# Interleaving the first k and z projection halves, and moving the rotary angle computation, with its buffers, later in the layer

A Trainium2 kernel in raw Bass, reviewed for correctness before it was run.

## The reference

~~~python
import math
import jax
import jax.numpy as jnp
from jax import lax
import numpy as np
D_MODEL = 1024
BATCH = 1
SEQ = 256
DEPTH = 2
CHUNK = 64
Q_BLOCK = 128
NORM_EPS = 1e-6
MAX_STREAM_OFFSET = 4096
GDN_HEADS = 8
GDN_DK = 128
GDN_DV = 128
CONV_WIDTH = 4
GDN_QKV = 2 * GDN_HEADS * GDN_DK + GDN_HEADS * GDN_DV
GDN_Z = GDN_HEADS * GDN_DV
MLA_HEADS = 8
MLA_Q_LORA = 384
MLA_KV_LORA = 256
MLA_NOPE = 128
MLA_ROPE = 64
MLA_V = 128
MLA_QK_DIM = MLA_NOPE + MLA_ROPE
ROPE_BASE = 10000.0
D_FF = 4 * D_MODEL
N_BRANCHES = 2
PROJ_SIZES = (GDN_QKV, GDN_Z, GDN_HEADS, GDN_HEADS, MLA_Q_LORA, MLA_KV_LORA, MLA_ROPE, N_BRANCHES * D_MODEL)
PROJ_WIDTH = GDN_QKV + GDN_Z + 2 * GDN_HEADS + MLA_Q_LORA + MLA_KV_LORA + MLA_ROPE + N_BRANCHES * D_MODEL
kernel_name = "hybrid_gdn_mla_sandwich_trunk"
def _rms_norm(x, w):
    xf = x.astype(jnp.float32)
    y = xf * lax.rsqrt(jnp.mean(xf * xf, axis=-1, keepdims=True) + NORM_EPS)
    return (y * w.astype(jnp.float32)).astype(x.dtype)
def _l2_norm(x):
    return x * lax.rsqrt(jnp.sum(x * x, axis=-1, keepdims=True) + NORM_EPS)
def _split_cols(t, sizes):
    outs, start = [], 0
    for s in sizes:
        outs.append(t[..., start:start + s])
        start += s
    return outs
def _causal_conv(x, w):
    s = x.shape[1]
    xp = jnp.pad(x, ((0, 0), (CONV_WIDTH - 1, 0), (0, 0)))
    out = xp[:, 0:s] * w[0]
    for j in range(1, CONV_WIDTH):
        out = out + xp[:, j:j + s] * w[j]
    return out
def _rope(x, cos, sin):
    half = x.shape[-1] // 2
    x1, x2 = x[..., :half], x[..., half:]
    return jnp.concatenate([x1 * cos - x2 * sin, x2 * cos + x1 * sin], axis=-1)
def _gated_delta_rule(q, k, v, g, beta):
    out_dtype = v.dtype
    q, k, v, g, beta = (t.astype(jnp.float32) for t in (q, k, v, g, beta))
    b, s, h, dk = q.shape
    dv = v.shape[-1]
    n = s // CHUNK
    q = q * dk ** -0.5
    to_chunks = lambda t: t.reshape(b, n, CHUNK, h, t.shape[-1]).transpose(0, 3, 1, 2, 4)
    q, k, v = to_chunks(q), to_chunks(k), to_chunks(v)
    g = g.reshape(b, n, CHUNK, h).transpose(0, 3, 1, 2)
    beta = beta.reshape(b, n, CHUNK, h).transpose(0, 3, 1, 2)
    gc = jnp.cumsum(g, axis=-1)
    idx = jnp.arange(CHUNK)
    incl = idx[:, None] >= idx[None, :]
    strict = idx[:, None] > idx[None, :]
    decay = jnp.exp(jnp.where(incl, gc[..., :, None] - gc[..., None, :], -jnp.inf))
    kb = k * beta[..., None]
    vb = v * beta[..., None]
    kk = jnp.einsum('bhncd,bhnmd->bhncm', kb, k) * decay
    lower = jnp.where(strict, kk, 0.0) + jnp.eye(CHUNK, dtype=kk.dtype)
    rhs = jnp.concatenate([vb, kb * jnp.exp(gc)[..., None]], axis=-1)
    sol = lax.linalg.triangular_solve(lower, rhs, left_side=True, lower=True, unit_diagonal=True)
    u, w = sol[..., :dv], sol[..., dv:]
    qk = jnp.einsum('bhncd,bhnmd->bhncm', q, k) * decay
    q_decay = q * jnp.exp(gc)[..., None]
    k_to_end = k * jnp.exp(gc[..., -1:] - gc)[..., None]
    g_end = jnp.exp(gc[..., -1])
    xs = tuple(jnp.moveaxis(t, 2, 0) for t in (qk, q_decay, k_to_end, u, w, g_end))
    def step(state, inp):
        qk_i, qd_i, kend_i, u_i, w_i, gend_i = inp
        v_new = u_i - jnp.einsum('bhck,bhkv->bhcv', w_i, state)
        o = jnp.einsum('bhck,bhkv->bhcv', qd_i, state) + jnp.einsum('bhcm,bhmv->bhcv', qk_i, v_new)
        state = state * gend_i[..., None, None] + jnp.einsum('bhck,bhcv->bhkv', kend_i, v_new)
        return state, o
    state0 = jnp.zeros((b, h, dk, dv), jnp.float32)
    _, o = lax.scan(step, state0, xs)
    o = o.transpose(1, 0, 3, 2, 4).reshape(b, s, h, dv)
    return o.astype(out_dtype)
def _chunk_causal_attention(q, k, v):
    b, s, h, dq = q.shape
    dv = v.shape[-1]
    nb = s // Q_BLOCK
    scale = dq ** -0.5
    k_chunk = jnp.arange(s) // CHUNK
    q_blocks = q.reshape(b, nb, Q_BLOCK, h, dq).transpose(1, 0, 2, 3, 4)
    def attend(args):
        qb, blk = args
        scores = jnp.einsum('bqhd,bkhd->bhqk', qb, k).astype(jnp.float32) * scale
        q_chunk = (blk * Q_BLOCK + jnp.arange(Q_BLOCK)) // CHUNK
        mask = k_chunk[None, :] <= q_chunk[:, None]
        p = jax.nn.softmax(jnp.where(mask, scores, -jnp.inf), axis=-1)
        return jnp.einsum('bhqk,bkhd->bqhd', p.astype(v.dtype), v)
    out = lax.map(attend, (q_blocks, jnp.arange(nb)))
    return out.transpose(1, 0, 2, 3, 4).reshape(b, s, h * dv)
def setup_inputs(seed: int = 0) -> dict:
    key = jax.random.key(seed)
    ks = jax.random.split(key, 20)
    def nrm(k, shape, fan_in):
        return jax.random.normal(k, shape, jnp.float32) * fan_in ** -0.5
    def gain(k, n):
        return 1.0 + 0.02 * jax.random.normal(k, (DEPTH, n), jnp.float32)
    x = jax.random.normal(ks[0], (BATCH, SEQ, D_MODEL), jnp.float32)
    offsets = jax.random.randint(ks[1], (BATCH, 1), 0, MAX_STREAM_OFFSET, dtype=jnp.int32)
    positions = offsets + jnp.arange(SEQ, dtype=jnp.int32)[None, :]
    w_in = nrm(ks[2], (DEPTH, D_MODEL, PROJ_WIDTH), D_MODEL)
    conv_w = nrm(ks[3], (DEPTH, CONV_WIDTH, GDN_QKV), CONV_WIDTH)
    A_log = jnp.log(jax.random.uniform(ks[4], (DEPTH, GDN_HEADS), jnp.float32, 1.0, 16.0))
    dt = jnp.exp(jax.random.uniform(ks[5], (DEPTH, GDN_HEADS), jnp.float32, math.log(1e-3), math.log(1e-1)))
    dt_bias = dt + jnp.log(-jnp.expm1(-dt))
    gdn_norm_w = gain(ks[6], GDN_DV)
    q_a_norm_w = gain(ks[7], MLA_Q_LORA)
    w_uq = nrm(ks[8], (DEPTH, MLA_Q_LORA, MLA_HEADS * MLA_QK_DIM), MLA_Q_LORA)
    kv_a_norm_w = gain(ks[9], MLA_KV_LORA)
    w_ukv = nrm(ks[10], (DEPTH, MLA_KV_LORA, MLA_HEADS * (MLA_NOPE + MLA_V)), MLA_KV_LORA)
    w_branch_a = nrm(ks[11], (DEPTH, GDN_HEADS * GDN_DV, D_MODEL), GDN_HEADS * GDN_DV)
    w_branch_b = nrm(ks[12], (DEPTH, MLA_HEADS * MLA_V, D_MODEL), MLA_HEADS * MLA_V)
    w_out = nrm(ks[13], (DEPTH, D_MODEL, D_MODEL), D_MODEL)
    pre_mix_norm_w = gain(ks[14], D_MODEL)
    post_mix_norm_w = gain(ks[15], D_MODEL)
    pre_ffn_norm_w = gain(ks[16], D_MODEL)
    post_ffn_norm_w = gain(ks[17], D_MODEL)
    w_ff1 = nrm(ks[18], (DEPTH, D_MODEL, D_FF), D_MODEL)
    w_ff2 = nrm(ks[19], (DEPTH, D_FF, D_MODEL), D_FF)
    return {"x": x, "positions": positions, "w_in": w_in, "conv_w": conv_w, "A_log": A_log,
            "dt_bias": dt_bias, "gdn_norm_w": gdn_norm_w, "q_a_norm_w": q_a_norm_w, "w_uq": w_uq,
            "kv_a_norm_w": kv_a_norm_w, "w_ukv": w_ukv, "w_branch_a": w_branch_a, "w_branch_b": w_branch_b,
            "w_out": w_out, "pre_mix_norm_w": pre_mix_norm_w, "post_mix_norm_w": post_mix_norm_w,
            "pre_ffn_norm_w": pre_ffn_norm_w, "post_ffn_norm_w": post_ffn_norm_w, "w_ff1": w_ff1, "w_ff2": w_ff2}
def reference(x, positions, w_in, conv_w, A_log, dt_bias, gdn_norm_w, q_a_norm_w, w_uq, kv_a_norm_w, w_ukv,
              w_branch_a, w_branch_b, w_out, pre_mix_norm_w, post_mix_norm_w, pre_ffn_norm_w, post_ffn_norm_w,
              w_ff1, w_ff2):
    b, s, _ = x.shape
    inv_freq = ROPE_BASE ** (-jnp.arange(0, MLA_ROPE, 2, dtype=jnp.float32) / MLA_ROPE)
    ang = positions.astype(jnp.float32)[..., None] * inv_freq
    cos, sin = jnp.cos(ang).astype(x.dtype), jnp.sin(ang).astype(x.dtype)
    for l in range(DEPTH):
        u = _rms_norm(x, pre_mix_norm_w[l])
        proj = u @ w_in[l]
        qkv_a, z_a, a_a, b_a, cq, ckv, k_rope, gate_logits = _split_cols(proj, PROJ_SIZES)
        qkv_a = jax.nn.silu(_causal_conv(qkv_a, conv_w[l]))
        q_a, k_a, v_a = _split_cols(qkv_a, (GDN_HEADS * GDN_DK, GDN_HEADS * GDN_DK, GDN_HEADS * GDN_DV))
        q_a = _l2_norm(q_a.reshape(b, s, GDN_HEADS, GDN_DK).astype(jnp.float32))
        k_a = _l2_norm(k_a.reshape(b, s, GDN_HEADS, GDN_DK).astype(jnp.float32))
        v_a = v_a.reshape(b, s, GDN_HEADS, GDN_DV)
        g_a = -jnp.exp(A_log[l].astype(jnp.float32)) * jax.nn.softplus(
            a_a.astype(jnp.float32) + dt_bias[l].astype(jnp.float32))
        beta_a = jax.nn.sigmoid(b_a.astype(jnp.float32))
        o_a = _gated_delta_rule(q_a, k_a, v_a, g_a, beta_a)
        o_a = _rms_norm(o_a, gdn_norm_w[l]) * jax.nn.silu(z_a.reshape(b, s, GDN_HEADS, GDN_DV))
        y_a = o_a.reshape(b, s, GDN_HEADS * GDN_DV) @ w_branch_a[l]
        q_b = (_rms_norm(cq, q_a_norm_w[l]) @ w_uq[l]).reshape(b, s, MLA_HEADS, MLA_QK_DIM)
        q_b = jnp.concatenate([q_b[..., :MLA_NOPE], _rope(q_b[..., MLA_NOPE:], cos[:, :, None, :], sin[:, :, None, :])], axis=-1)
        kv_b = (_rms_norm(ckv, kv_a_norm_w[l]) @ w_ukv[l]).reshape(b, s, MLA_HEADS, MLA_NOPE + MLA_V)
        k_nope, v_b = kv_b[..., :MLA_NOPE], kv_b[..., MLA_NOPE:]
        k_pe = jnp.broadcast_to(_rope(k_rope, cos, sin)[:, :, None, :], (b, s, MLA_HEADS, MLA_ROPE))
        k_b = jnp.concatenate([k_nope, k_pe], axis=-1)
        y_b = _chunk_causal_attention(q_b, k_b, v_b) @ w_branch_b[l]
        gates = jax.nn.sigmoid(gate_logits.reshape(b, s, N_BRANCHES, D_MODEL))
        h = gates[:, :, 0] * y_a + gates[:, :, 1] * y_b
        x = x + _rms_norm(h @ w_out[l], post_mix_norm_w[l])
        u = _rms_norm(x, pre_ffn_norm_w[l])
        f = jnp.square(jax.nn.relu(u @ w_ff1[l])) @ w_ff2[l]
        x = x + _rms_norm(f, post_ffn_norm_w[l])
    return x
_drawn_inputs = setup_inputs
def setup_inputs(seed=0):
    import zlib
    import numpy as np
    out = dict(_drawn_inputs(seed))
    spreads = {}
    factors = {'gdn_norm_w': 15.228,
     'q_a_norm_w': 8.0,
     'kv_a_norm_w': 6.715,
     'pre_ffn_norm_w': 2.968,
     'post_ffn_norm_w': 3.231}
    for name, (base, spread) in spreads.items():
        noise = np.random.default_rng([zlib.crc32(name.encode()), seed]).standard_normal(out[name].shape)
        drawn = base * np.exp(spread * noise) if base else spread * noise
        out[name] = jnp.asarray(drawn.astype(out[name].dtype))
    for name, factor in factors.items():
        out[name] = (out[name] * factor).astype(out[name].dtype)
    return out
~~~

## The kernel before

This version passed the check below.

Parts that the change does not touch are left out, as marked.

~~~python
from contextlib import ExitStack
import math
import numpy as np
import concourse.bass as bass
from concourse import mybir
F32 = mybir.dt.float32
F32R = mybir.dt.float32r
I32 = mybir.dt.int32
ALU = mybir.AluOpType
ACT = mybir.ActivationFunctionType
AX = mybir.AxisListType.X
P = 128
DEPTH, D, S = 2, 1024, 256
KD = D // P
NT = S // P
H, DK = 8, 128
ROPE, QL, KVL = 64, 384, 256
KQ, KKV = QL // P, KVL // P
EPS = 1e-6
CHUNK = 64
QKV = 3 * H * DK
FF = 4 * D
KF = FF // P
PIECE = 1024
PI_BELOW = 3.1415925
TURN = 2.0 * math.pi
TURN_TOP = 6.28125
TURN_MID = round((TURN - TURN_TOP) * 2 ** 22) / 2 ** 22
TURN_PARTS = (TURN_TOP, TURN_MID, TURN - TURN_TOP - TURN_MID)
ROUND = 1.5 * 2 ** 23
TRIG_STEPS = 24
RING = 4
QUAD = 32
PAIRS = [0, 2, 1, 3]
KK_BANK = [0, 1, 2, 0]
KS_BANK = [4, 3]
QK_BANK = [1, 3, 0, 2]
SIZES = [2, 4, 8, 16]
PRE_MIX, POST_MIX, PRE_FFN, POST_FFN, CONV = 0, KD, 2 * KD, 3 * KD, 4 * KD
QA = CONV + 4 * (QKV // P)
KVA = QA + KQ
GDN = KVA + KKV
ALOG = GDN + 1
DTB = ALOG + H
NPRM = DTB + H
C_ID, C_UT, C_NEG, C_M1, C_IQ, C_LV, C_ONE, C_PERM, C_AM, C_FREQ = 0, 128, 256, 384, 416, 448, 512, 640, 768, 1024
C_SEL = C_FREQ + 4
NCST = C_SEL + 8
def jobs_of_a_layer():
    jobs, n = [], 0
    for kind, numbers, pieces in (("lat", range(3), 2), ("k", range(1), 2), ("z", range(1), 2), ("k", range(1, 4), 2),
                                  ("z", range(1, 4), 2), ("v", range(2), 2), ("gate", range(1), 2), ("v", range(2, 4), 2),
                                  ("q", range(4), 2),
                                  ("kn", range(4), 0.5), ("vt", range(4), 0.5), ("uq", (4, 5, 0, 1, 2, 3), 1),
                                  ("gate", range(1, 8), 2), ("ya", range(4), 2), ("yb", range(4), 2),
                                  ("out", range(4), 2), ("ff1", range(16), 2), ("ff2", range(4), 8)):
        for i in numbers:
            jobs.append((kind, i, list(range(int(n), max(int(n) + 1, int(n + pieces))))))
            n += pieces
    for j, (kind, i, pieces) in enumerate(jobs):
        if kind in ("lat", "ff1") and i == 0:
            p = pieces[0]
            jobs[j] = (kind, 0, [p, p + 2])
            jobs[j + 1] = (kind, 1, [p + 1, p + 3])
    return jobs, int(n)
JOBS, NPIECE = jobs_of_a_layer()
JOB = {(kind, i): j for j, (kind, i, _) in enumerate(JOBS)}
EVAC_BY_ACT = {"v", "q", "k", "uq", "kn", "vt", "z", "gate"}
ISSUED = sorted((p, j) for j, (_, _, pieces) in enumerate(JOBS) for p in pieces)
NJOB = len(JOBS)
NACT_EVAC = sum(k in EVAC_BY_ACT for k, _, _ in JOBS)
NDVE_EVAC = NJOB - NACT_EVAC
def steps_through(n, job=False):
    if job:
        return 1 + ISSUED.index((JOBS[n][2][-1], n))
    if n < 0:
        return n + 1
    return sum(len([q for q in p if q <= n]) for _, _, p in JOBS)
NSTEP = steps_through(NJOB - 1, job=True)
def evacs_through(j):
    mine = JOBS[j][0] in EVAC_BY_ACT
    return mine, sum((k in EVAC_BY_ACT) == mine for k, _, _ in JOBS[:j + 1])
def schedule():
    o = [("xsplit", 0), ("xsplit", 1), ("sq", 0), ("sq", 1), ("sqsum", 0), ("sq", 2), ("sq", 3), ("sqsum", 1)]
    late = []
    def job(kind, i, after=None):
        o.append(("job", JOB[kind, i]))
        flush()
        if after:
            late.append((after, i))
    def half(kind, i):
        o.append(("half", JOB[kind, i]))
    def flush():
        o.extend(late)
        late.clear()
    half("lat", 0)
    half("lat", 1)
    job("lat", 0)
    job("lat", 1)
    o += [("norm", 0), ("u", 0), ("u", 1), ("u", 2), ("u", 3)]
    job("lat", 2)
    half("k", 0)
    job("k", 0)
    o += [("logits", 0), ("logits", 1)]
    half("z", 0)
    o += [("logits", 2), ("conv", 0)]
    job("z", 0)
    half("k", 1)
    o += [("gc", 0), ("selectors", 0)]
    job("k", 1)
    o += [("dt", 0), ("conv", 1)]
    half("k", 2)
    o += [("eg", 0), ("dexp", 0), ("dt", 1), ("dexp", 1)]
    job("k", 2)
    o += [("eg", 1), ("dexp", 2), ("dexp", 3), ("conv", 2), ("turn", 0)]
    half("k", 3)
    o += [("silu", 0), ("ksq", 0), ("silu", 1), ("ksq", 1)]
    job("k", 3)
    o += [("silu", 2), ("ksq", 2), ("conv", 3)]
    half("z", 1)
    o += [("ksum", 0), ("ksum", 1), ("ksc", 0), ("silu", 3), ("ksq", 3)]
    job("z", 1)
    o += [("kk", 0), ("kk", 1), ("ksum", 2), ("ksum", 3), ("ksc", 1), ("ksr", 0), ("latn", 0)]
    half("z", 2)
    o += [("kk", 2), ("kk", 3), ("turn", 1), ("x1", 0)]
    job("z", 2)
    o += [("zero", 0), ("latn", 1)]
    half("z", 3)
    job("z", 3)
    between = [(kind, part, i) for kind in "vq" for i in range(4) for part in (half, job)]
    behind = {n: [] for n in range(len(between) + 3)}
    for n in range(8):
        behind[2 * n + 2].append(("conv", 4 + n))
        behind[2 * n + 3].append(("silu", 4 + n))
    behind[0] += [("zsilu", i) for i in range(4)] + [("trig", 0)]
    behind[0].append(("latm", 0))
    behind[1] += [("latl", 0), ("latm", 1)]
    behind[2].append(("latl", 1))
    for n, at_ in enumerate((7, 9, 10, 13)):
        behind[at_].insert(0, ("vtrans", n))
    for n, at_ in enumerate((1, 3)):
        behind[at_].insert(0, ("ktrans", n))
    steps = [[(step, lv)] for lv in range(len(SIZES)) for step in ("lvP", "lvV")]
    steps += [[(step, 0)] for step in ("pairP", "pairV", "lastP", "lastV")]
    steps += [[(step, 0), (step, 1)] for step in ("t_v0", "t_st", "t_ks", "t_v1")]
    for n, (kind, part, i) in enumerate(between):
        if n == 4:
            half("gate", 0)
        o.extend(steps[n])
        if n == 4:
            job("gate", 0)
        part(kind, i)
        o.extend(behind[n])
    job("kn", 0)
    o += behind[16] + [("q2", 0)]
    job("kn", 1)
    o += [("qk", 0), ("qk", 1), ("qd", 0), ("kr", 0)]
    job("kn", 2)
    o += behind[17]
    job("kn", 3)
    o += [("q2", 1), ("q2", 2), ("q2", 3), ("lnexp", 1), ("t_o", 0)]
    job("vt", 0)
    o += [("qk", 2), ("qk", 3), ("qd", 1)]
    job("vt", 1)
    job("vt", 2)
    o.append(("t_o", 1))
    job("vt", 3)
    o.append(("osq", 0))
    for n, i in enumerate((4, 5, 0, 1, 2, 3)):
        job("uq", i)
        if i >= 4:
            late.append(("qrope", i - 4))
        if 1 <= n <= 4:
            o.append(("onrm", n - 1))
        if n < 3:
            o.append(("osq", n + 1))
    o += [("exptanh", 0), ("sc", 0), ("osplit", 0), ("osplit", 1)]
    for n in range(6):
        job("gate", 1 + n)
        if n:
            o.append(("pv", n - 1))
        else:
            o.append(("sc", 1))
        o.append(("tr", n))
        if n + 2 < 6:
            o.append(("sc", n + 2))
        if n < 2:
            o.append(("osplit", 2 + n))
    job("gate", 7)
    o += [("pv", 5), ("lnexp", 2)]
# ... lines 191 to 195 left out
    for i in range(4):
        job("out", i)
        if i in (1, 2):
            o.append(("yadd", i - 1))
    o += [("ysum", 0), ("post", 0), ("fsplit_x", 0)]
    half("ff1", 0)
    half("ff1", 1)
    for i in range(16):
        o.append(("job", JOB["ff1", i]))
        if i == 0:
            o.append(("squares", 1))
        if i == 1:
            o.append(("norm", 1))
            flush()
            half("ff1", 2)
            o.append(("rows", 0))
        flush()
        late.append(("fsplit", i))
    flush()
    for i in range(4):
        job("ff2", i)
        if i in (1, 2):
            o.append(("yadd", 1 + i))
    o += [("ysum", 1), ("post", 1)]
    return o
ORDER = schedule()
assert [n for what, n in ORDER if what == "job"] == list(range(NJOB))
def build(nc, x_in, pos_in, w_in, prm_in, cst_in, out):
    with ExitStack() as ctx:
# ... lines 225 to 233 left out
        def psum(name):
            return ctx.enter_context(nc.psum_tensor(name, [P, 512], F32))
# ... lines 236 to 254 left out
        KIB = 1024
# ... lines 256 to 267 left out
        DT = ph("DT", [P, 4, 4, P], 76)
        LT = ph("LT", [P, 4, 4, P], 60)
        XT = ph("XT", [P, 4, 4, P], 68)
        AT = DT
# ... lines 272 to 277 left out
        krb = ph("krb", [64, S], 123)
        q2 = ph("q2", [P, H, S], 32)
        latT = ph("latT", [P, 5, S], 84)
        lath = ph("lath", [P, 5, S], 89, F32R)
        latl = ph("latl", [P, 5, S], 94, F32R)
        qn = ph("qn", [P, H, S], 99)
        qr = ph("qr", [P, 4, S], 107)
        kn = ph("kn", [P, H, S], 111)
        krz = ph("krz", [P, 2, S], 84)
        gate0 = ph("gate0", [P, 2, S], 86)
        vt = ph("vt", [P, NT, H, DK], 120)
        utmp = ph("utmp", [P, KD, S], 99)
        usq = ph("usq", [P, KD, S], 107)
        Xq = ph("Xq", [P, 4, 4, QUAD], 52)
        XTq = ph("XTq", [P, 4, 4, QUAD], 54)
        PBq = ph("PBq", [P, 4, 4, QUAD], 56)
        W64 = ph("W64", [P, 4, 4, 64], 120)
        qd = ph("qd", [P, H, P], 128)
        zs = ph("zs", [P, H, S], 16)
        vn0 = ph("vn0", [P, H, DK], 52)
        st = ph("st", [P, H, DK], 56)
        vn1 = ph("vn1", [P, H, DK], 60)
        rr = ph("rr", [P, H, DK], 64)
        oT = ph("oT", [P, H, S], 24)
        oh = ph("oh", [P, H, S], 91, F32R)
        ol = ph("ol", [P, H, S], 32, F32R)
        gates = ph("gates", [P, 2, KD, S], 40)
        E = [ph(f"E{i}", [P, 512], 60 + 2 * i) for i in range(2)]
        PT = [ph(f"PT{i}", [P, 512], 64 + 2 * i) for i in range(2)]
        ah = ph("ah", [P, H, S], 68, F32R)
        al = ph("al", [P, H, S], 76, F32R)
        hA = ph("hA", [P, KD, S], 16)
        hB = [ph(f"hB{i}", [P, 512], 24 + 2 * i) for i in range(2)]
        hh = ph("hh", [P, KD, S], 99, F32R)
        hl = ph("hl", [P, KD, S], 111, F32R)
        fuh = ph("fuh", [P, KD, S], 0, F32R)
        ful = ph("ful", [P, KD, S], 8, F32R)
        yT = ph("yT", [P, KD, S], 120)
        fusq = ph("fusq", [P, KD, S], 24)
        fh = ph("fh", [P, KF, S], 16, F32R)
        fl = ph("fl", [P, KF, S], 48, F32R)
        fr = [ph(f"fr{i}", [P, 512], 80 + 2 * i) for i in range(4)]
        pos_i = ph("pos_i", [P, S], 40, I32)
        ang = ph("ang", [P, 5, S], 41)
        dense = [psum(f"dense{i}") for i in range(3)]
        sides = ctx.enter_context(nc.psum_tensor("sides", [P, 5, 512], F32))
        side = [sides[:, i, :] for i in range(5)]
        k_squares = [sq[0], sq[1], rn[0], rn[1]]
        ident = cst[:, C_ID:C_ID + P]
        upto = cst[:, C_UT:C_UT + P]
        future = cst[:, C_NEG:C_NEG + P]
        minus_below1 = cst[:, C_M1:C_M1 + QUAD]
        ident_q = cst[:, C_IQ:C_IQ + QUAD]
        ones = cst[:, C_ONE:C_ONE + P]
        perm = cst[:, C_PERM:C_PERM + P]
        amask = cst[:, C_AM:C_AM + S]
        def over_heads(ap, n):
            return ap.rearrange("p (a w) -> p a w", a=1).broadcast_to([P, n, ap.shape[1]])
        def along(ap, w):
            return ap.rearrange("p (n a) -> p n a", a=1).broadcast_to([P, ap.shape[1], w])
        def broadcast_gate(h, t):
            half, e = divmod(h, 4)
            c0 = e % 2 * S + t * P
            return sides[:, 2 * half + e // 2, c0:c0 + P]
        def broadcast_gates(half, t):
            return sides[:, 2 * half:2 * half + 2, :].rearrange("p b (e t c) -> p b e t c", e=2, t=NT)[:, :, :, t, :]
        def beta_places(ap):
            return ap.rearrange("p (t n) -> p t n", t=NT)[:, :, 8:16]
        def half_places(ap, half):
            return ap.rearrange("p (t n) -> p t n", t=NT)[:, :, 8 + 4 * half:12 + 4 * half]
        def S_(name):
            return ctx.enter_context(nc.semaphore(name))
        loaded = [S_(f"loaded{i}") for i in range(RING)]
        s_tab, s_prm, s_in, s_out = S_("s_tab"), S_("s_prm"), S_("s_in"), S_("s_out")
        s_x = [S_(f"s_x{c}") for c in range(4)]
        s_warm = S_("s_warm")
        s_sel, s_bias, s_trig, s_sin = S_("s_sel"), S_("s_bias"), S_("s_trig"), S_("s_sin")
        hi_ready, lo_ready, steps_done = S_("hi_ready"), S_("lo_ready"), S_("steps_done")
        act_evac, dve_evac = S_("act_evac"), S_("dve_evac")
        rises_per_layer = {}
        def signal(name, rises):
            s = S_(name)
            rises_per_layer[s.name] = rises
            return s
        fu_hi, fu_lo = (signal("fu_hi", 8), signal("fu_lo", 8))
        x_hi, x_lo = (signal("x_hi", 8), signal("x_lo", 8))
# ... lines 364 to 409 left out
        def conv_job(n):
            return JOB["kvq"[n // 4], n % 4]
        def heads_of(g):
            return range(4 * (g % 2), 4 * (g % 2) + 4)
        def piece_width(n):
            kind = next(k for k, _, p in JOBS if n in p)
            return KQ * 256 if kind == "uq" else PIECE
        def splits_wanted(l, what, n):
            if what == "job":
                return min(l * NPIECE + JOBS[n][2][-1] + RING, DEPTH * NPIECE)
            if what == "half":
                return l * NPIECE + JOBS[n][2][0] + RING
            if what == "u":
                return l * NPIECE + (8 if n >= 2 else 0)
# ... lines 424 to 427 left out
        for l in range(DEPTH):
            for what, n in ORDER:
                goal = max(seen, splits_wanted(l, what, n))
                splits_at.append(range(seen, goal))
                seen = goal
        assert seen == DEPTH * NPIECE
# ... lines 434 to 436 left out
        def _(sp):
            def x_part(c):
                sp.dma_start(xT[:, 2 * c:2 * c + 2, :], x_in[:, 2 * c:2 * c + 2, :]).then_inc(s_x[c], 16)
            for n in range(DEPTH * NPIECE):
# ... lines 441 to 447 left out
                if n == RING - 1:
                    sp.dma_start(cst[:, 0:C_FREQ], cst_in[:, 0:C_FREQ]).then_inc(s_in, 16)
                    sp.dma_start(pos_i[:], pos_in).then_inc(s_tab, 16)
                    sp.dma_start(cst[:, C_FREQ:NCST], cst_in[:, C_FREQ:NCST]).then_inc(s_tab, 16)
            for c in range(4):
# ... lines 453 to 457 left out
        def _(pe):
# ... lines 459 to 465 left out
                    by_act, n = evacs_through(j - 3)
                    if by_act:
                        pe.wait_ge(act_evac, l * NACT_EVAC + n)
                    else:
                        pe.wait_ge(dve_evac, l * NDVE_EVAC + n)
            def piece(l, n):
                pe.wait_ge(lo_ready, l * NPIECE + n + 1 + RING)
                return whi[n % RING], wlo[n % RING]
            def chunk_alone(o_, n, c, k0, ahi, alo, first, last):
                h_, l_ = whi[n % RING], wlo[n % RING]
                for k in range(4):
                    ws = slice(k * 256 + c * P, k * 256 + (c + 1) * P)
                    mm(o_, h_[:, ws], ahi[:, k0 + k, :], start=first and k == 0, stop=False, skip_group_check=True)
                    mm(o_, h_[:, ws], alo[:, k0 + k, :], start=False, stop=False, skip_group_check=True)
                    x_ = mm(o_, l_[:, ws], ahi[:, k0 + k, :], start=False, stop=last and k == 3, skip_group_check=True)
                return x_
            def chunk_products(bank, n, k0, kcount, cols, ahi, alo, first, last, total_k, need=None, kfrom=0):
                h_, l_ = whi[n % RING], wlo[n % RING]
                nch = cols // P
                for k in range(kfrom, kcount):
                    if need is not None:
                        need(k0 + k)
                    for c in range(nch):
                        ws = slice(k * cols + c * P, k * cols + (c + 1) * P)
                        o_ = bank[:, c * S:(c + 1) * S]
                        is_first = first and k == 0 and c == 0
                        is_last = last and k == kcount - 1 and c == nch - 1
                        mm(o_, h_[:, ws], ahi[:, k0 + k, :], start=is_first, stop=False, skip_group_check=True)
                        mm(o_, h_[:, ws], alo[:, k0 + k, :], start=False, stop=False, skip_group_check=True)
                        x_ = mm(o_, l_[:, ws], ahi[:, k0 + k, :], start=False, stop=is_last, skip_group_check=True)
                return x_
            def half(l, j):
                kind, i, pieces = JOBS[j]
                a_, b_ = {"lat": (xh, xl), "ff1": (fuh, ful)}.get(kind, (uh, ul))
                def need(k):
                    if kind == "k" and i == 0 and k % 2 == 0:
                        pe.wait_ge(u_lo, due(l, u_lo, k // 2 + 1))
                    if kind == "lat" and i == 0:
                        pe.wait_ge(x_lo, due(l, x_lo, k + 1))
                    if kind == "ff1" and i == 0:
                        pe.wait_ge(fu_lo, due(l, fu_lo, k + 1))
                n = pieces[0]
                if kind == "ff1" and i < 2 or kind == "lat" and l:
                    p0, p1 = (JOBS[JOB[kind, e]][2][0] for e in range(2))
                    b0, b1 = (dense[JOB[kind, e] % 3] for e in range(2))
                    if i == 0:
                        banks_free(l, j)
                        piece(l, p0)
                        chunk_products(b0, p0, 0, 2, 256, a_, b_, True, False, KD, need)
                        banks_free(l, j + 1)
                        piece(l, p1)
                        chunk_products(b1, p1, 0, 2, 256, a_, b_, True, False, KD)
                        chunk_products(b0, p0, 0, 4, 256, a_, b_, False, False, KD, need, 2).then_inc(steps_done, 1)
                    else:
                        chunk_products(b1, p1, 0, 4, 256, a_, b_, False, False, KD, None, 2).then_inc(steps_done, 1)
                    return
                banks_free(l, j)
                piece(l, n)
                chunk_products(dense[j % 3], n, 0, 4, 256, a_, b_, True, False, KD, need).then_inc(steps_done, 1)
            def job(l, j):
                kind, i, pieces = JOBS[j]
                bank = dense[j % 3]
                begun = ("half", j) in ORDER
                if not begun:
                    banks_free(l, j)
                if kind in ("v", "q", "k", "z", "gate", "lat"):
                    a_, b_ = (xh, xl) if kind == "lat" else (uh, ul)
                    def need(k):
                        if kind == "lat" and i == 0:
                            pe.wait_ge(x_lo, due(l, x_lo, k + 1))
                        if kind == "k" and i == 0 and k % 2 == 0:
                            pe.wait_ge(u_lo, due(l, u_lo, k // 2 + 1))
                    for h_, n in enumerate(pieces):
                        if begun and h_ == 0:
                            continue
                        piece(l, n)
                        r = chunk_products(bank, n, 4 * h_, 4, 256, a_, b_, h_ == 0, h_ == 1, KD, need)
                        r.then_inc(steps_done, 1)
                elif kind in ("out", "ff2") and i == 3:
                    w = kind == "ff2"
                    a_, b_ = (fh, fl) if w else (hh, hl)
                    for h_, n in enumerate(pieces):
                        piece(l, n)
                        if n == pieces[-1]:
                            ysum_first(l, w)
                        r = chunk_alone(bank[:, 0:S], n, 0, 4 * h_, a_, b_, h_ == 0, n == pieces[-1])
                        if n == pieces[-1]:
                            r.then_inc(y_first, 1)
                        r = chunk_alone(side[2][:, 0:S], n, 1, 4 * h_, a_, b_, h_ == 0, n == pieces[-1])
                        r.then_inc(steps_done, 1)
                elif kind in ("ya", "yb", "out"):
                    a_, b_ = {"ya": (oh, ol), "yb": (ah, al), "out": (hh, hl)}[kind]
                    if kind == "yb" and i == 0:
                        pe.wait_ge(pv_lo, due(l, pv_lo, 6))
                    def need(k):
                        if kind == "ya" and i == 0:
                            pe.wait_ge(on_lo, due(l, on_lo, k // 2 + 1))
                        if kind == "out" and i == 0:
                            pe.wait_ge(h_lo, due(l, h_lo, k // 2 + 1))
                    for h_, n in enumerate(pieces):
# ... lines 566 to 588 left out
                elif kind == "vt":
# ... lines 590 to 598 left out
                    r.then_inc(steps_done, 1)
                elif kind == "ff1":
                    def need1(k):
                        if i == 0:
                            pe.wait_ge(fu_lo, due(l, fu_lo, k + 1))
                    for h_, n in enumerate(pieces):
                        if begun and h_ == 0:
                            continue
                        piece(l, n)
# ... lines 608 to 616 left out
            def norm(l, w):
                q_ = fusq if w else usq
                pe.wait_ge(s_in, 16)
                for c in (0, 1, 4, 5) if w else (0, 1):
                    if w and c % 4 == 0:
                        pe.wait_ge(sq_sum_pool, due(l, sq_sum_pool, c // 4 + 1))
                    if not w and c == 0:
                        pe.wait_ge(sq_sum_dve, due(l, sq_sum_dve, 3))
                    r = mm(side[0][:, 0:S], ones, q_[:, c, :], start=(c == 0), stop=(c == (5 if w else 1)))
                r.then_inc(sumsq, 1)
            def rows(l, n):
                small_rows(side[4])
            def logits(l, part):
                if part:
                    return
                pe.wait_ge(dve_evac, l * NDVE_EVAC + evacs_through(JOB["lat", 2])[1])
                for t in range(NT):
                    r = mm(side[2][:, 16 * t:16 * t + 16], krx[64:80, t * P:(t + 1) * P], cst[64:80, C_ID + 64:C_ID + 80],
# ... lines 635 to 693 left out
            def ktrans(l, half):
# ... lines 695 to 701 left out
                r.then_inc(ktrans_mm, 1)
            def kk(l, n):
                g = PAIRS[n]
                pe.wait_ge(silu_done, due(l, silu_done, 2 if n < 2 else 4))
# ... lines 706 to 827 left out
            def qrope(l, i):
                if i == 0:
                    pe.wait_ge(kr_out, due(l, kr_out, 2))
                else:
                    pe.wait_ge(qr_b, due(l, qr_b, 2 * i - 1))
                pe.wait_ge(act_evac, l * NACT_EVAC + evacs_through(JOB["uq", 4 + i])[1])
                mm(side[4][:], perm, qr[:, 2 * i:2 * i + 2, :], start=True, stop=True).then_inc(qr_mm, 1)
            def sc(l, n):
                qt, hs = unit(n)
                w = P * (qt + 1)
                if n == 0:
                    pe.wait_ge(t_oo, due(l, t_oo, 2))
                    pe.wait_ge(kr_out, due(l, kr_out, 2))
                    pe.wait_ge(qr_out, due(l, qr_out, 2))
                    pe.wait_ge(act_evac, l * NACT_EVAC + evacs_through(JOB["uq", 1])[1])
                elif n == 1:
                    pe.wait_ge(act_evac, l * NACT_EVAC + evacs_through(JOB["uq", 3])[1])
                else:
                    pe.wait_ge(sm_mask, due(l, sm_mask, n - 1))
# ... lines 847 to 880 left out
            def ysum(l, w):
# ... lines 882 to 884 left out
                r.then_inc(y_mm, 1)
                if w == 0 or l + 1 < DEPTH:
                    for _n in range(7):
                        mm(side[4][:, 0:S], ones, cst[:, C_ID:C_ID + S], start=True, stop=True)
            do = dict(norm=norm, rows=rows, logits=logits, dt=dt, job=job, gc=gc, vtrans=vtrans, ksum=ksum, latn=latn, kr=kr_, ktrans=ktrans, kk=kk, qk=qk,
                      lvP=lvP, lvV=lvV, pairP=pairP, pairV=pairV, lastP=lastP, lastV=lastV, half=half, t_v0=t_v0, t_st=t_st, t_ks=t_ks, t_v1=t_v1, t_o=t_o, onrm=onrm,
                      sc=sc, tr=tr, pv=pv, ysum=ysum, qrope=qrope)
# ... lines 892 to 896 left out
        def _(act):
            A = nc.scalar.activation
# ... lines 899 to 910 left out
            def x_there(l, w, c):
                if l == 0 and w == 0:
                    act.wait_ge(s_x[c], 16)
                else:
                    act.wait_ge(x_done, due(l, x_done, 8 * w + 2 * c + 2))
            def xsplit(l, part):
                for e in (range(2), range(2, KD))[part]:
                    if l:
                        act.wait_ge(x_done, due(l, x_done, e + 1))
                    elif e % 2 == 0:
                        act.wait_ge(s_x[e // 2], 16)
                    if l == 0 and e == 0:
                        act.wait_ge(s_prm, 16)
                    A(xh[:, e, :], xT[:, e, :], ACT.Identity,
# ... lines 925 to 947 left out
            def fsplit_x(l, _):
                for c in range(KD):
                    act.wait_ge(x_done, due(l, x_done, 8 + c + 1))
                    A(fuh[:, c, :], xT[:, c, :], ACT.Identity,
                      scale=prm_all[:, l, PRE_FFN + c:PRE_FFN + c + 1]).then_inc(fu_hi, 1)
            def logits(l, part):
                if part == 0:
                    act.wait_ge(ab_z, due(l, ab_z, 2))
# ... lines 956 to 965 left out
            def job(l, j):
                kind, i, _ = JOBS[j]
                bank = dense[j % 3]
                if kind not in EVAC_BY_ACT and kind not in ("lat", "out", "ff2"):
                    return
                if kind in ("out", "ff2") and i == 3:
                    w = kind == "ff2"
                    act.wait_ge(y_add, due(l, y_add, 2 * w + 2))
# ... lines 974 to 980 left out
                if kind in ("v", "q", "k"):
# ... lines 982 to 989 left out
                    copy(cb[n % 2][:], bank[:]).then_inc(act_evac, 1)
                elif kind == "lat":
                    if i < 2:
                        A(sq_kv[:] if i == 0 else sq_q[:, 0:512], bank[:], ACT.Square).then_inc(lat_sq, 1)
# ... lines 994 to 1017 left out
            def silu(l, n):
                dst = conv_place(n)[0][:, 2 * (n % 4):2 * (n % 4) + 2, :]
                act.wait_ge(conv_mid, due(l, conv_mid, 6 * (n + 1)))
                A(dst, dst, ACT.Silu).then_inc(silu_done, 1)
            def zsilu(l, i):
                z_ = zs[:, 2 * i:2 * i + 2, :]
                act.wait_ge(act_evac, l * NACT_EVAC + evacs_through(JOB["z", i])[1])
                A(z_, z_, ACT.Silu).then_inc(z_silu, 1)
            def ksq(l, i):
# ... lines 1027 to 1039 left out
            def osq(l, i):
# ... lines 1041 to 1043 left out
                A(sq[i % 2][:], oT[:, 2 * i:2 * i + 2, :].rearrange("p c s -> p (c s)"), ACT.Square).then_inc(o_sq, 1)
            def trig(l, _):
                if l == 0:
                    act.wait_ge(s_trig, TRIG_STEPS)
                    A(cosT[:], ang[:, 0, :], ACT.Sin).then_inc(s_sin, 1)
                    A(sinT[:], ang[:, 1, :], ACT.Sin, scale=cst[:, C_FREQ + 1:C_FREQ + 2]).then_inc(s_sin, 1)
            def lnexp(l, _):
                nc.scalar.preload_act_table_set("natural_log_exp_and_others")
            def selectors(l, _):
                if l == 0:
                    act.wait_ge(s_tab, 2 * 16)
                    copy(sel[:], cst[:, C_SEL:C_SEL + 8]).then_inc(s_sel, 1)
            def eg(l, half):
                if half == 0:
                    act.wait_ge(gc_copied, due(l, gc_copied, 4))
# ... lines 1059 to 1061 left out
                A(qd[:, 4 * half:4 * half + 4, :].rearrange("p (b e) c -> p b e c", b=2), broadcast_gates(half, 1),
                  ACT.Exp).then_inc(dec_eg, 1)
            def dexp(l, n):
                g = PAIRS[n]
                act.wait_ge(dt_arg, due(l, dt_arg, n + 1))
# ... lines 1067 to 1076 left out
            def by_e(ap):
                return ap.rearrange("p g e c -> p e g c")
            def x1(l, _):
                act.wait_ge(kk_out, due(l, kk_out, 4))
                for b in range(4):
# ... lines 1082 to 1149 left out
            def fsplit(l, i):
                act.wait_ge(f_sq, due(l, f_sq, i + 1))
                copy(fh[:, 2 * i:2 * i + 2, :], fr[i % 4][:]).then_inc(f_hi, 1)
            do = dict(xsplit=xsplit, trig=trig, sq=sq_, squares=squares, norm=norm, u=u_, fsplit_x=fsplit_x, logits=logits, job=job, silu=silu, ksq=ksq, ksr=ksr, q2=q2_, osq=osq, lnexp=lnexp, latn=latn, latm=lat_scale,
                      dexp=dexp, selectors=selectors, eg=eg, zsilu=zsilu, x1=x1, pairP=pairP, pairV=pairV, lastP=lastP, lastV=lastV, t_st=t_st, t_o=t_o, onrm=onrm, osplit=osplit, sc=sc, tr=tr, pv=pv, exptanh=exptanh,
                      hsplit=hsplit, post=post, fsplit=fsplit)
            nc.scalar.preload_act_table_set("natural_log_exp_and_others")
# ... lines 1157 to 1165 left out
        def _(dve):
            V = nc.vector
            TT, TS, STT = V.tensor_tensor, V.tensor_scalar, V.scalar_tensor_tensor
# ... lines 1169 to 1207 left out
            def turn(l, part):
                if l:
                    return
                A_ = lambda i: ang[:, i, :]
                if part == 0:
                    dve.wait_ge(s_tab, 2 * 16)
                    V.tensor_copy(A_(2), pos_i[:]).then_inc(s_trig, 1)
                    dve.wait_ge(s_trig, 1)
                    TS(A_(2), A_(2), cst[:, C_FREQ:C_FREQ + 1], None, ALU.mult).then_inc(s_trig, 1)
# ... lines 1217 to 1232 left out
                TS(A_(part), A_(part), PI_BELOW, -PI_BELOW, ALU.min, ALU.max).then_inc(s_trig, 1)
            def logits(l, part):
                by_t = lambda n: sm[:, n, :].rearrange("p (t n) -> p t n", t=NT)
                over_t = lambda ap: ap.rearrange("p (a n) -> p a n", a=1).broadcast_to([P, NT, H])
# ... lines 1237 to 1260 left out
            def gc(l, _):
# ... lines 1262 to 1268 left out
                TT(gcT[QUAD:QUAD + 8, :], side[2][0:8, 128:384], f32(gcT[0:8, :]), ALU.subtract).then_inc(gc_copied, 1)
            def conv(l, n):
                dst, chunk0 = conv_place(n)
                dve.wait_ge(tap0, due(l, tap0, n + 1))
# ... lines 1273 to 1307 left out
            def lat_scale(l, n):
                a_, b_ = (2, 5) if n else (0, 2)
                dve.wait_ge(lat_r, due(l, lat_r, 2 * n + 2))
                dve.wait_ge(dve_evac, l * NDVE_EVAC + evacs_through(JOB["lat", 2 * n])[1])
                TT(latT[:, a_:b_, :], latT[:, a_:b_, :], over_heads(rl[n][:], b_ - a_), ALU.mult).then_inc(lat_norm, 1)
            def lat_low(l, n):
# ... lines 1314 to 1341 left out
            def ktrans(l, half):
                dve.wait_ge(ktrans_mm, due(l, ktrans_mm, half + 1))
                dve.wait_ge(gc_exp, due(l, gc_exp, 2))
                TT(ktok[:, 4 * half:4 * half + 4, :], heads4(side[4][:]), along(small(13, 0, 4 * half), P),
                   ALU.mult).then_inc(ktrans_out, 1)
            def kk(l, n):
                g = PAIRS[n]
                dve.wait_ge(kk_mm, due(l, kk_mm, n + 1))
# ... lines 1350 to 1355 left out
            def qk(l, n):
                g = PAIRS[n]
                dve.wait_ge(qk_mm, due(l, qk_mm, n + 1))
                TT(AT[:, g], heads4(side[QK_BANK[n]][:]), DT[:, g], ALU.mult).then_inc(qk_out, 1)
            def x1(l, _):
                def each(ap):
                    return ap.rearrange("p (a b c) -> p a b c", a=1, b=1).broadcast_to([P, 4, 4, QUAD])
# ... lines 1363 to 1429 left out
            def job(l, j):
                kind, i, _ = JOBS[j]
                bank = dense[j % 3]
                if kind in EVAC_BY_ACT:
                    return
# ... lines 1435 to 1437 left out
                if kind == "ya":
                    dve.wait_ge(act_evac, l * NACT_EVAC + evacs_through(JOB["gate", i])[1])
                    STT(hA[:, pair, :], gates[:, 0, pair, :] if i else gate0[:], 1.0, b2, ALU.add, ALU.mult).then_inc(dve_evac, 1)
                elif kind == "lat":
                    dve.wait_ge(lat_sq, due(l, lat_sq, i + 1))
                    for c in range(2 if i < 2 else 1):
# ... lines 1444 to 1449 left out
                elif kind in ("out", "ff2"):
                    w = kind == "ff2"
                    for c in range(2):
                        dve.wait_ge(y_sq, due(l, y_sq, 5 * w + (4 + c if i == 3 else i + 1)))
                        src = side[2][:, 0:S] if c and i == 3 else bank[:, c * S:(c + 1) * S]
                        x_ = TS(yT[:, 2 * i + c, :], src, col(l, (POST_FFN if w else POST_MIX) + 2 * i + c),
                                None, ALU.mult)
                    x_.then_inc(dve_evac, 1)
                elif kind == "yb":
                    dve.wait_ge(act_evac, l * NACT_EVAC + evacs_through(JOB["gate", 4 + i])[1])
                    STT(hB[i % 2][:].rearrange("p (c s) -> p c s", c=2), gates[:, 1, pair, :], 1.0, b2, ALU.add,
                        ALU.mult).then_inc(dve_evac, 1)
# ... lines 1462 to 1473 left out
            def post(l, w):
                dve.wait_ge(y_r, due(l, y_r, 2 * w + 2))
                dve.wait_ge(dve_evac, l * NDVE_EVAC + evacs_through(JOB["ff2" if w else "out", 3])[1])
                def times_norm(c0, c1):
                    cs = slice(c0, c1)
# ... lines 1479 to 1529 left out
        def _(pool):
            G = nc.gpsimd.tensor_tensor
# ... lines 1532 to 1567 left out
            def fsplit(l, i):
                pool.wait_ge(dve_evac, l * NDVE_EVAC + evacs_through(JOB["ff1", i])[1])
                G(fr[i % 4][:], fr[i % 4][:], fr[i % 4][:], ALU.mult).then_inc(f_sq, 1)
            do = dict(squares=squares, yadd=yadd, qd=qd_, zero=zero, osq=osq, osplit=osplit, fsplit=fsplit)
# ... lines 1572 to 1652 left out
def kernel(**inputs):
# ... lines 1654 to 1665 left out
    aps = [nc.dram_tensor(n, v.shape, mybir.dt.from_np(v.dtype), kind="ExternalInput").ap() for n, v in arrays.items()]
    out = nc.dram_tensor("out_t", (P, KD, S), F32, kind="ExternalOutput").ap()
# ... lines 1668 to 1672 left out
~~~

## The change

The first k job and the first z job now share the start of the layer, as the first two ff1 jobs already do. The tensor engine can work on z with the first chunks of `u` while the later chunks are still being normalised, so their pieces are renumbered alternately and their halves run as a pair. The position reduction moves out of the busy k and z phases into the v/q phase, and the sine and cosine lookups move later within the v/q phase. Their buffers move to the space that `kn` takes later.

~~~diff
--- before.py
+++ after.py
@@ -57,12 +57,12 @@
         for i in numbers:
             jobs.append((kind, i, list(range(int(n), max(int(n) + 1, int(n + pieces))))))
             n += pieces
     for j, (kind, i, pieces) in enumerate(jobs):
-        if kind in ("lat", "ff1") and i == 0:
+        if kind in ("lat", "ff1", "k") and i == 0:
             p = pieces[0]
             jobs[j] = (kind, 0, [p, p + 2])
-            jobs[j + 1] = (kind, 1, [p + 1, p + 3])
+            jobs[j + 1] = (*jobs[j + 1][:2], [p + 1, p + 3])
     return jobs, int(n)
 JOBS, NPIECE = jobs_of_a_layer()
 JOB = {(kind, i): j for j, (kind, i, _) in enumerate(JOBS)}
 EVAC_BY_ACT = {"v", "q", "k", "uq", "kn", "vt", "z", "gate"}
@@ -99,21 +99,20 @@
     job("lat", 1)
     o += [("norm", 0), ("u", 0), ("u", 1), ("u", 2), ("u", 3)]
     job("lat", 2)
     half("k", 0)
+    half("z", 0)
     job("k", 0)
-    o += [("logits", 0), ("logits", 1)]
-    half("z", 0)
-    o += [("logits", 2), ("conv", 0)]
+    o += [("logits", 0), ("logits", 1), ("logits", 2), ("conv", 0)]
     job("z", 0)
     half("k", 1)
     o += [("gc", 0), ("selectors", 0)]
     job("k", 1)
     o += [("dt", 0), ("conv", 1)]
     half("k", 2)
     o += [("eg", 0), ("dexp", 0), ("dt", 1), ("dexp", 1)]
     job("k", 2)
-    o += [("eg", 1), ("dexp", 2), ("dexp", 3), ("conv", 2), ("turn", 0)]
+    o += [("eg", 1), ("dexp", 2), ("dexp", 3), ("conv", 2)]
     half("k", 3)
     o += [("silu", 0), ("ksq", 0), ("silu", 1), ("ksq", 1)]
     job("k", 3)
     o += [("silu", 2), ("ksq", 2), ("conv", 3)]
@@ -121,9 +120,9 @@
     o += [("ksum", 0), ("ksum", 1), ("ksc", 0), ("silu", 3), ("ksq", 3)]
     job("z", 1)
     o += [("kk", 0), ("kk", 1), ("ksum", 2), ("ksum", 3), ("ksc", 1), ("ksr", 0), ("latn", 0)]
     half("z", 2)
-    o += [("kk", 2), ("kk", 3), ("turn", 1), ("x1", 0)]
+    o += [("kk", 2), ("kk", 3), ("x1", 0)]
     job("z", 2)
     o += [("zero", 0), ("latn", 1)]
     half("z", 3)
     job("z", 3)
@@ -131,12 +130,15 @@
     behind = {n: [] for n in range(len(between) + 3)}
     for n in range(8):
         behind[2 * n + 2].append(("conv", 4 + n))
         behind[2 * n + 3].append(("silu", 4 + n))
-    behind[0] += [("zsilu", i) for i in range(4)] + [("trig", 0)]
+    behind[0] += [("zsilu", i) for i in range(4)]
     behind[0].append(("latm", 0))
     behind[1] += [("latl", 0), ("latm", 1)]
     behind[2].append(("latl", 1))
+    behind[9].append(("turn", 0))
+    behind[11].append(("turn", 1))
+    behind[13].append(("trig", 0))
     for n, at_ in enumerate((7, 9, 10, 13)):
         behind[at_].insert(0, ("vtrans", n))
     for n, at_ in enumerate((1, 3)):
         behind[at_].insert(0, ("ktrans", n))
@@ -316,10 +318,10 @@
         fusq = ph("fusq", [P, KD, S], 24)
         fh = ph("fh", [P, KF, S], 16, F32R)
         fl = ph("fl", [P, KF, S], 48, F32R)
         fr = [ph(f"fr{i}", [P, 512], 80 + 2 * i) for i in range(4)]
-        pos_i = ph("pos_i", [P, S], 40, I32)
-        ang = ph("ang", [P, 5, S], 41)
+        pos_i = ph("pos_i", [P, S], 111, I32)
+        ang = ph("ang", [P, 5, S], 112)
         dense = [psum(f"dense{i}") for i in range(3)]
         sides = ctx.enter_context(nc.psum_tensor("sides", [P, 5, 512], F32))
         side = [sides[:, i, :] for i in range(5)]
         k_squares = [sq[0], sq[1], rn[0], rn[1]]
@@ -504,12 +506,13 @@
                         pe.wait_ge(x_lo, due(l, x_lo, k + 1))
                     if kind == "ff1" and i == 0:
                         pe.wait_ge(fu_lo, due(l, fu_lo, k + 1))
                 n = pieces[0]
-                if kind == "ff1" and i < 2 or kind == "lat" and l:
-                    p0, p1 = (JOBS[JOB[kind, e]][2][0] for e in range(2))
-                    b0, b1 = (dense[JOB[kind, e] % 3] for e in range(2))
-                    if i == 0:
+                if kind in ("ff1", "lat") and i < 2 and (kind == "ff1" or l) or kind in ("k", "z") and i == 0:
+                    j0 = j - (i if kind in ("ff1", "lat") else kind == "z")
+                    p0, p1 = (JOBS[j0 + e][2][0] for e in range(2))
+                    b0, b1 = (dense[(j0 + e) % 3] for e in range(2))
+                    if j == j0:
                         banks_free(l, j)
                         piece(l, p0)
                         chunk_products(b0, p0, 0, 2, 256, a_, b_, True, False, KD, need)
                         banks_free(l, j + 1)
~~~

## The check

The check is the build for the chip, then a run in the instruction-level simulator with its race detector on. The run must end, and the outputs must be finite and agree with the reference within bounds. The ways it can end:

A. it passes
B. a data race: two accesses to the same memory (SBUF, PSUM or DRAM) that nothing orders, a PSUM bank conflict among them
C. a semaphore race: a wait that different increments can meet, or an increment or clear that is not ordered with a wait and can change what the wait sees
D. deadlock or hang: instructions wait on each other for ever, whether the build finds the cycle, the simulator stops, or the run times out
E. NaN or inf turns up in an output or on the way
F. wrong values: finite, but they differ from the reference by more than the check allows
G. a read of memory that was never written or still holds another tile's data, or an access out of bounds
H. the build refuses the kernel: no space, an operand or instruction that the hardware rules do not allow, or a check of the builder such as low-precision accumulation
I. the chip stops the program with an error

## The review, before the run

**SBUF places: `pos_i` and `ang` (highest risk).** The third argument of `ph` is an offset in KiB per partition. `DT` at 76 holds 8 KiB and ends at 84, where `krz` starts; `qr` at 107 holds 4 KiB and ends at 111, where `kn` starts.

The new places are `pos_i = ph("pos_i", [P, S], 111, I32)`, covering 111–112, and `ang = ph("ang", [P, 5, S], 112)`, covering 112–117. They are free of `qr` and lie inside `kn` (111–119), which is first written at `job("kn", 0)`, after `behind[13]`.

However, `usq = ph("usq", [P, KD, S], 107)` is 8·256·4 = 8 KiB and covers 107–115. Its chunk 4 is exactly KiB 111, so `pos_i` and `usq[:, 4, :]` are the same bytes. `ang` rows 0–2 are `usq` chunks 5–7.

- Writer 1 of KiB 111 is SP's `sp.dma_start(pos_i[:], pos_in).then_inc(s_tab, 16)`. It is issued at `n == RING - 1`, within the first four weight pieces, and the change leaves it there.
- Writer 2 is ScalarE's `("sq", 2)` at the head of layer 0. With four `sq` steps over eight chunks, step 2 should fill chunks 4 and 5. Its body is not shown.
- A DVE reader follows. `norm` waits for `due(l, sq_sum_dve, 3)` and multiplies only chunks 0 and 1, so chunks 4–7 must have been folded in by `sqsum`.

Nothing visible orders these accesses. On ScalarE, `x_there` waits for `s_x[c]` in layer 0, and the first `s_tab` wait is in `selectors`, after `job("k", 1)` has begun. On SP no visible wait precedes the DMA. The `s_x` increments come from other DMAs, and sharing a queue does not order completions; the Trainium skill's DMA page says only the completion semaphore does.

Whichever write lands last, a value is damaged. If the DMA lands between `sq` and `sqsum`, integer positions replace a chunk of squares. If `sq` lands last, `turn` part 0 reads squares as positions, because it now runs in `behind[9]`, long after. At the old place, 40, nothing shown is live this early. The race detector should report DMA against ScalarE, or against DVE, before any output is compared.

**Piece numbers.** `lat` takes pieces 0–5. `k` 0 becomes [6, 8] and `z` 0 becomes [7, 9], and `jobs[j + 1][:2]` keeps the `z` kind. PE runs half k (6), half z (7), job k (8), job z (9), so `steps_done` still rises in `ISSUED` order. Host packing is not shown; it already has to follow alternating pieces for `lat` and `ff1`.

**Ring and splits.** The goals at half k, half z, job k and job z are 10, 11, 12 and 13, the same totals as before. Piece 7 is needed inside half k, and `("u", 2)` already asks for 8 splits. Piece 10 reuses the slot of piece 6, and piece 11 that of piece 7; both are finished earlier in PE order. No cycle found.

**PSUM banks.** k0 is job 3 in `dense[0]` and z0 is job 4 in `dense[1]`. `banks_free(l, j)` and `banks_free(l, j + 1)` wait for lat 0 and lat 1. Each bank gets one `start` and then only accumulation. Safe.

**u readiness.** k waits for `u_lo` 1 and 2 before the chunks that z reads in its first piece, and for 3 and 4 in job k before z's second piece. Safe.

**Branch selection.** `j0` gives 3 for both k0 and z0, still pairs `ff1` 0/1, and pairs `lat` 0/1 only for `l > 0`. Safe.

**Moved steps.** `turn` 0, `turn` 1 and `trig` keep their order. The visible steps that rotate the keys and queries, such as `qrope`, come after `behind[13]`. `logits` 2 only loses the half z step in front of it. Safe as far as shown.

Least trusted place: `pos_i` at 111, under `usq`.

A 7%, B 79%, C 1%, D 2%, E 2%, F 7%, G 1%, H 1%, I 0%

Forecast: B.

## The result

The version failed with a data race.

~~~text
RaceCondition: Single-core race (core 0)
WRITE(usq_109) without proper synchronization with prior op WRITE(pos_i_145) that updates s_tab to 16, but this WRITE only waited on s_tab >= 0. The prior op is SDMA packets on HWDGE queue of SP (qSPDynamicHW) engines 0,1,2,3,4,5,6,7,8,9,10,11,12,13,14,15 (#9 on engine 0).
Prior Instruction I-163 :  SP DMACopy out=[dt.int32@pos_i_145_set:[[256, 128], [1, 256]]] in=[dt.int32@pos_set:[[256, 128], [1, 256]]] queue=qSPDynamicHW mode=Copy oob_is_err=True cce_op=AluOpType.bypass single_packet=False ant_dge_precooked=True  update:S[s_tab]+=16
Current Instruction I-10601 : ACT Activation wait:S[s_x2]>=16 out=[dt.float32@usq_109_set+1024:[[2048, 128], [1, 512]]] in=[dt.float32@xT_49_set+1024:[[2048, 128], [1, 512]], 0, 1, 0] func=ActivationFunctionType.Square  update:S[squared]++1
~~~

## The repair

A later version passed the same check. Against the failing version:

~~~diff
--- before.py
+++ after.py
@@ -313,19 +313,19 @@
         hh = ph("hh", [P, KD, S], 99, F32R)
         hl = ph("hl", [P, KD, S], 111, F32R)
         fuh = ph("fuh", [P, KD, S], 0, F32R)
         ful = ph("ful", [P, KD, S], 8, F32R)
         yT = ph("yT", [P, KD, S], 120)
         fusq = ph("fusq", [P, KD, S], 24)
         fh = ph("fh", [P, KF, S], 16, F32R)
         fl = ph("fl", [P, KF, S], 48, F32R)
         fr = [ph(f"fr{i}", [P, 512], 80 + 2 * i) for i in range(4)]
-        pos_i = ph("pos_i", [P, S], 111, I32)
+        pos_i = ph("pos_i", [P, S], 58, I32)
         ang = ph("ang", [P, 5, S], 112)
         dense = [psum(f"dense{i}") for i in range(3)]
         sides = ctx.enter_context(nc.psum_tensor("sides", [P, 5, 512], F32))
         side = [sides[:, i, :] for i in range(5)]
         k_squares = [sq[0], sq[1], rn[0], rn[1]]
         ident = cst[:, C_ID:C_ID + P]
         upto = cst[:, C_UT:C_UT + P]
         future = cst[:, C_NEG:C_NEG + P]
         minus_below1 = cst[:, C_M1:C_M1 + QUAD]
~~~

## Why

The fault is the new address of `pos_i`. The third argument of `ph` is a KiB offset within each partition.

- `usq = ph("usq", [P, KD, S], 107)` holds 8 chunks of 256 fp32, 1 KiB each, and covers KiB 107 to 115. Chunk 4 starts at 107 + 4 = 111.
- `pos_i = ph("pos_i", [P, S], 111, I32)` holds 256 int32, 1 KiB, and covers KiB 111 to 112. It is exactly `usq` chunk 4.

The message gives the same figures. The ScalarE write starts at `usq_109_set+1024` and runs for 512 elements. 1024 / 256 is chunk 4, so it covers chunks 4 and 5, KiB 111 to 113. Its wait, `S[s_x2]>=16`, is `act.wait_ge(s_x[c], 16)` with c = 2, so it is the `("sq", 2)` step of layer 0.

The other party is SP's `sp.dma_start(pos_i[:], pos_in).then_inc(s_tab, 16)`, issued among the first weight pieces. Completion of that DMA is signalled through `s_tab`. In the code shown, ScalarE first waits for it in `selectors`, which comes well after the `sq` steps in `ORDER`. The `s_x` semaphores count other DMAs. So the activation has seen only `s_tab >= 0`, and the two writes are unordered.

The reported order has the DMA as the prior operation. In that order the squares replace the positions. `turn` part 0 now runs in `behind[9]`, and its `V.tensor_copy(A_(2), pos_i[:])` would convert the bits of the squares as integers. The race stopped the check before values were compared.

At the old address, 40, no buffer shown is written that early. The move put a buffer filled at the very start of the kernel into space that looks free only later in the layer.

The repair changes one line, `pos_i = ph("pos_i", [P, S], 58, I32)`. KiB 58 to 59 lies after `PBq` (56 to 58) and before `LT` (60 to 68). Of the buffers printed, `st` (56 to 60) and `fl` (48 to 80) also cover it. `st` is named for `t_st`, which `steps` places at n = 13, after `turn` 0 behind n = 9. `fl` belongs to the FFN.

This cures the fault and does not merely silence the check, because the two writers no longer share bytes. A ScalarE wait on `s_tab` before `sq` would have ordered the writes and still destroyed the positions (not run).

`ang` stays at 112 in the repaired version. Its first three rows still lie on `usq` chunks 5 to 7. No DMA shown fills `ang`; `turn` writes it long after `norm` has consumed the sums, and that version passed. The k/z interleaving, the piece numbers and the moved `turn` and `trig` steps are also unchanged in the passing version, so none of them is enough to cause this race.

The evidence does not settle which of the two writes would land last on a chip. Nor does it show which wait orders the `turn` read of `pos_i` before the later write of `st`; only the passing run speaks for that.

## On a chip

Yes, if the squares land after the positions, the rotary angles are computed from garbage, and since `cosT` and `sinT` are filled only at `l == 0`, both layers use them; if the DMA lands between `sq` and `sqsum`, the first norm of layer 0 is wrong too. No error need be raised. This rests on the code and on the Trainium skill's DMA page, which leaves the completion semaphore as the only ordering a kernel author has; no chip run is shown.

## The review in hindsight

The review was right, and the deciding step was the address sum "Its chunk 4 is exactly KiB 111, so `pos_i` and `usq[:, 4, :]` are the same bytes", followed by finding that ScalarE's first `s_tab` wait comes too late. It inferred from four `sq` steps over eight chunks that step 2 writes chunks 4 and 5, and the message confirms this.

Two smaller points were loose. "Whichever write lands last, a value is damaged" is too strong: a DMA that landed after `sqsum` had read chunk 4 for the last time would harm nothing. The review also noted that `ang` rows 0 to 2 overlap `usq` chunks 5 to 7, but never closed that overlap. In the code shown `ang` is written only by `turn`, late in the layer, and the repair leaves it in place.

## What to carry to other kernels

When a buffer gets a new hand-assigned address, compute its byte range and list every buffer that covers those bytes from its first write to its last read. For a buffer filled by a DMA, the lifetime starts when the DMA is issued, not at the compute step that reads it. Moving the reader later lengthens that lifetime. If two lifetimes overlap, a semaphore wait between the two writers alone does not protect the last read of the earlier data, so move one buffer, or make its fill wait for the last read of the other.
